# Two-layer modulated mixer with pooling, windowed attention, gates and convolutions

A Trainium2 kernel in Tile, and a series of changes to it. Each change is traced through the code, then its result is given.

Weights arrive as `w_raw` tiles, are split into `w_hi` and `w_lo`, and feed three matmul products per k block that accumulate in PSUM. In the attention part the generator `stream` computes the q, k and gate projections in single steps, while the n loop issues scores, transposes and values for 4 heads pairs of 4 blocks each. Engine order there is the order of the code, and secondary ACT and DVE work waits in the list `low`. `drain` emits entries of `low` from the front while `credit` is above zero, and `force(tag)` emits everything up to the last entry with that tag before a consumer needs it. Fills of the modulation rows enter only when `low` is empty, and slots in `w_raw`, `bo` and `ps_o` are freed by the queued readers.

## The inputs

The reference program's inputs, by name, type and shape:

~~~text
x_prompt: float32 [1, 128, 1024]
x_sample: float32 [1, 512, 1024]
cache_k: float32 [1, 1, 8, 128, 64]
cache_v: float32 [1, 1, 8, 128, 64]
c: float32 [1, 1024]
c_ctx: float32 [1024]
norm_g: float32 [2, 1024]
w_mod: float32 [2, 1024, 3072]
b_mod: float32 [2, 3072]
w_in_even: float32 [1, 1024, 3072]
w_pool: float32 [1, 4, 128, 128]
pool_scale: float32 [1, 512]
rpb: float32 [1, 8, 15, 31]
w_out_even: float32 [1, 1024, 1024]
w_in_odd: float32 [1, 1024, 3584]
conv_c: float32 [1, 3, 512]
conv_d: float32 [1, 31, 512]
conv_d_b: float32 [1, 512]
ln_g: float32 [1, 512]
ln_b: float32 [1, 512]
w_out_odd: float32 [1, 1024, 1024]
final_g: float32 [1024]
~~~

## The kernel

This version passes the check below. Parts that the changes do not touch are left out, as marked.

~~~python
from contextlib import ExitStack
from functools import partial
import numpy as np
import concourse.bacc as bacc
import concourse.bass as bass
import concourse.tile as tile
from concourse import mybir
from concourse.bass_utils import run_bass_kernel_spmd
from concourse.masks import make_identity
F32 = mybir.dt.float32
F32R = mybir.dt.float32r
BF16 = mybir.dt.bfloat16
AF = mybir.ActivationFunctionType
ALU = mybir.AluOpType
ET = mybir.EngineType
AX = mybir.AxisListType
P = 128
D = 1024
NK = 8
TP = 128
TS = 512
T = TP + TS
H0 = 384
PB = 128
HALVES = ((0, H0), (H0, T))
AHEAD = 2
FILL_P, FILL_V, FILL_O, FILL_A = (2, 1, 1, 1, 1, 1, 0, 1, 0), (2, 2, 2, 2), (1, 1), 14
GW = 64
ROWS = 8
NH = 8
HD = 64
EPS = 1e-6
NEG = -1e30
RB = 15 * 31
RBW = 576
STEPS = ((1, 2, 1), (1, 2, 1), (1, 2, 1), (1, 2, 1)) + ((1, 2, 1), (1, 2, 1), (1, 2, 1), (1, 1, 1)) * 2
STEPS += ((1, 1, 0), (1, 2, 0), (1, 1, 0), (1, 1, 1))
PADC = 15
TG = TP + PADC + TS + 1
UPAD = 8
SMALL = [
# ... lines 42 to 44 left out
OFF = {}
# ... lines 46 to 49 left out
NSMALL = _o
def build(nc, tc, ctx, a):
    V, S, G, PE = nc.vector, nc.scalar, nc.gpsimd, nc.tensor
    PS = bass.MemoryType.PSUM
    const = ctx.enter_context(tc.tile_pool(name="const", bufs=1))
    hpool = ctx.enter_context(tc.tile_pool(name="hpool", bufs=1))
    opool = ctx.enter_context(tc.tile_pool(name="opool", bufs=16))
    wpool = ctx.enter_context(tc.tile_pool(name="wpool", bufs=4))
    cond = const.tile([P, 2 * NK], F32, name="cond")
    small = const.tile([P, NSMALL], F32, name="small")
    def sm(name):
        lo, hi = OFF[name]
        return small[:, lo:hi]
    def view(t, off, dims):
        return bass.AP(tensor=t.tensor, offset=t.offset + off, ap=[list(t.ap[0])] + [list(d) for d in dims])
    def two(t, n):
        return t.rearrange("p (a b) -> p a b", b=n)
    conds = const.tile([P, NK, 32], F32, name="conds")
    G.memset(conds, 0.0)
    eps = const.tile([P, 1], F32, name="eps")
    G.memset(eps, EPS)
    eps2 = const.tile([P, 1], F32, name="eps2")
    ones = const.tile([P, P], F32, name="ones")
    G.memset(ones, 1.0 / D)
    warm = ones.bitcast(BF16)
    sel = const.tile([P, 4, P], F32, name="sel")
# ... lines 76 to 78 left out
    ident = const.tile([P, P], F32, name="ident")
    make_identity(nc, ident)
    fold = const.tile([P, 4], F32, name="fold")
    G.tensor_tensor(view(fold, 0, [[2, 2], [1, 2]]), view(ident, 0, [[32, 2], [1, 2]]), view(ident, 64, [[32, 2], [1, 2]]),
                    op=ALU.add)
    mod = [const.tile([P, 3, NK, 2], F32, name=f"mod{l}") for l in range(2)]
    hs = [const.tile([P, NK, 2], F32, name=f"hs{l}") for l in range(2)]
    h_hi = [hpool.tile([P, T], F32R, name=f"h_hi{k}") for k in range(NK)]
    h_lo = [hpool.tile([P, T], F32R, name=f"h_lo{k}") for k in range(NK)]
    def behind(op, prev):
        tc.add_manual_dep(op.ins, prev.ins.name,
                          mybir.DependencyInfo(mybir.DependencyClass.NoSync, mybir.DependencyReason.DATA), reason="order")
    pins = []
    roots = []
    def split(hi, lo, src):
        op = S.copy(hi, src)
        for prev in pins:
            behind(op, prev)
        V.tensor_tensor(lo, src, hi.bitcast(F32), op=ALU.subtract)
    def dma_w(src, eng=S):
        raw = wpool.tile([P, D], F32, name="w_raw", bufs=2)
        eng.dma_start(raw, src)
        return raw
    def split_w(raw):
        hi = wpool.tile([P, D], F32R, name="w_hi")
        lo = wpool.tile([P, D], F32R, name="w_lo")
        split(hi, lo, raw)
        return hi, lo
# ... lines 107 to 114 left out
    ready, live, pre = [], [], []
    def prefetch():
        while order and len(pre) < 2:
            pre.append(dma_w(order.pop(0), nc.sync))
    def ahead():
        while (order or pre) and len(live) + len(ready) < 4 and len(ready) < AHEAD:
            ready.append(split_w(pre.pop(0) if pre else dma_w(order.pop(0))))
    def next_w(free=0, more=True):
        del live[:free]
        ahead()
        live.append(ready.pop(0))
        if more:
            ahead()
        return live[-1]
    def ahead_behind(op):
        pins.append(op)
        ahead()
        pins.clear()
    def mm_k(ps, w, x_hi, x_lo, k, first, last, hs_=(0, 1)):
        hi, lo = w
        ks = slice(k * P, (k + 1) * P)
        trips = ((hi, x_hi), (hi, x_lo), (lo, x_hi))
        for i, (ww, xx) in enumerate(trips):
            for hf in hs_:
                t0, t1 = HALVES[hf]
                PE.matmul(ps[:, PB + t0:PB + t1], ww[:, ks], xx[k][:, t0:t1],
                          start=(first and i == 0), stop=(last and i == 2))
    def mtile(pool, x_hi, x_lo, more=True):
        w = next_w(len(live), more)
        ps = pool.tile([P, 1024], F32, name="mm")
        for k in range(NK):
            mm_k(ps, w, x_hi, x_lo, k, k == 0, k == NK - 1)
        return ps
    def full(ps):
        return ps[:, PB:PB + T]
    def ps_sample(ps):
        return view(ps, PB, [[384, 2], [1, 256]])
    def ps_prompt(ps):
        return ps[:, PB + 256:PB + 384]
    def tok_sample(t):
        return view(t, 0, [[384, 2], [1, 256]])
    SEGS = ((0, slice(256, 384)), (1, None))
    def seg_view(t, seg):
        return tok_sample(t) if seg is None else t[:, seg]
    def stat_add(stat, acc, n, on, first, last):
        w = n // 4
        for g in range(4):
            PE.matmul(stat[32 * g:32 * g + 32, 0:w], on[:, 0:32], acc[:, g * w:(g + 1) * w], start=first, stop=last,
                      tile_position=(0, 32 * g))
    def rsqrt_bcast(stat, rs, bc, n, scale=1.0):
        w = n // 4
        roots.append(S.activation(rs[:, 0:w], stat[:, 0:w], AF.Sqrt, bias=eps, scale=scale))
        op = V.reciprocal(rs[:, 0:w], rs[:, 0:w])
        for g in range(4):
            PE.matmul(bc(g, w), sel[:, g, :], rs[:, 0:w], start=True, stop=True)
        return op
    bm = [sm("b_mod").rearrange("p (l j k) -> p l j k", l=2, j=3)[:, l] for l in range(2)]
    ng = [sm("norm_g").rearrange("p (l k) -> p l k", l=2)[:, l] for l in range(2)]
    def mod_scale(l, k0, n):
        V.scalar_tensor_tensor(hs[l][:, k0:k0 + n, :], mod[l][:, 1, k0:k0 + n, :], 1.0,
                               ng[l][:, k0:k0 + n].unsqueeze(2).broadcast_to([P, n, 2]), op0=ALU.add, op1=ALU.mult)
    def make_h(l, k, xr, tmp):
        h = tmp.tile([P, T], F32, name="h32")
        for c, seg in SEGS:
            S.activation(seg_view(h, seg), seg_view(xr, seg), AF.Identity, bias=mod[l][:, 0, k, c:c + 1],
                         scale=hs[l][:, k, c:c + 1])
        S.copy(h_hi[k], h)
        return h
# ... lines 183 to 185 left out
    def silu_gb(ps, name):
        t = opool.tile([P, T], F32, name=name, tag="o")
        S.activation(t, full(ps), AF.Silu)
        return t
    def natural(t, mh):
        return view(t, 32 * mh, [[8, 4], [GW, 8], [1, 8]])
    def grouped(ps, mh):
        return view(ps, PB + 384 * mh, [[64, 4], [8, 8], [1, 8]])
    def silu_ga(ps, name):
        t = opool.tile([P, T], F32, name=name, tag="o")
        for mh in range(2):
            S.activation(natural(t, mh), grouped(ps, mh), AF.Silu)
        S.activation(t[:, TS:T], ps_prompt(ps), AF.Silu)
        return t
    modc = ExitStack()
    modp = modc.enter_context(tc.tile_pool(name="modp", bufs=2, side="right"))
    condb = modp.tile([P, 2, D], F32, name="condb", bufs=1)
    junk = modp.tile([P, D], BF16, name="junk", bufs=1)
# ... lines 204 to 207 left out
    def dma_wt():
        if len(wts) < len(todo):
            wt = modp.tile([P, D], F32, name="wt")
            nc.sync.dma_start(wt, a["w_modT"][todo[len(wts)]])
            wts.append(wt)
# ... lines 213 to 227 left out
    pmm = ctx.enter_context(tc.tile_pool(name="pmm", bufs=2, space=PS))
    with ExitStack() as st:
        sp = st.enter_context(tc.tile_pool(name="start", bufs=1))
        tmp = st.enter_context(tc.tile_pool(name="starttmp", bufs=2))
        pp = st.enter_context(tc.tile_pool(name="startps", bufs=1, space=PS))
        st.enter_context(tc.manual_schedule(engines={ET.PE, ET.Activation, ET.DVE, ET.SP}))
        wm_f = a["w_mod"]
        def load_mod(d, n=2):
            for j in range(n):
                t = tmp.tile([P, NK, P], F32, name="wm", bufs=11)
                nc.sync.dma_start(t.rearrange("p k n -> p (k n)"), wm_f[len(wms) % 2, d])
                wms.append(t)
        wms = []
        nc.sync.dma_start(cond, a["cond"])
        xk = [opool.tile([P, T], F32, name=f"x{k}", tag="o") for k in range(NK)]
# ... lines 243 to 249 left out
        def macc():
            return pp.tile([P, 512], F32, name="modacc", bufs=1)
        mtr = pp.tile([P, 512], F32, name="modtr", bufs=1)
        bc = pp.tile([P, 1024], F32, name="mm")
        def keep_warm(n):
            for _ in range(n):
                PE.matmul(bc[:, 0:256], warm[:, 0:P], warm, start=True, stop=True)
# ... lines 257 to 259 left out
        for k in range(NK):
            sq = tmp.tile([P, T], F32, name="sq", bufs=3)
# ... lines 262 to 265 left out
        rs = sp.tile([P, T // 4], F32, name="rs")
        r0 = opool.tile([P, T], F32, name="r0", tag="o")
# ... lines 268 to 271 left out
        def mod_rows(d):
            acc = macc()
            for k in range(NK):
                for j in range(2):
                    g = 2 * (k % 2) + j
                    PE.matmul(acc[32 * g:32 * g + 32, 0:P], conds[:, k, :], wms[2 * d + j][:, k, :],
                              start=(k < 2), stop=(k >= NK - 2), tile_position=(0, 32 * g))
            rows = tmp.tile([P, P], F32, name="mod_rows")
            V.tensor_copy(rows, acc[:, 0:P])
            return rows
        def mod_fin(d, rows):
            PE.matmul(mtr[:, 384:388], rows, fold, start=True, stop=True)
            V.tensor_tensor(mod[0][:, 0:2, d, :], two(mtr[:, 384:388], 2),
                            bm[0][:, 0:2, d].unsqueeze(2).broadcast_to([P, 2, 2]), op=ALU.add)
            mod_scale(0, d, 1)
        def xr(k):
            V.tensor_tensor(two(xk[k], 320), two(xk[k], 320), bc2 if k < 2 else two(r0, 320), op=ALU.mult)
        h32 = {}
        def hk(k):
            h32[k] = make_h(0, k, xk[k], tmp)
        def lo(k):
            V.tensor_tensor(h_lo[k], h32[k], h_hi[k].bitcast(F32), op=ALU.subtract)
        def warm_up(n):
            for _ in range(n):
                PE.matmul(mtr[:, 160:288], warm[:, 0:P], warm[:, 0:P], start=True, stop=True)
# ... lines 297 to 308 left out
        fps = [pmm.tile([P, 1024], F32, name="mm") for _ in range(2)]
        def mains(k, ts=(0, 1, 2)):
            for i in ts:
                mm_k(fps[i], first[i], h_hi, h_lo, k, k == 0, k == NK - 1)
# ... lines 313 to 327 left out
        fps.append(pp.tile([P, 1024], F32, name="mm"))
# ... lines 329 to 368 left out
    att = attc.enter_context(tc.tile_pool(name="att", bufs=2))
    ctxv = att.tile([P, 512], F32, name="ctxv", bufs=1)
    vt = att.tile([P, 5, 512], F32, name="vt", bufs=1)
    NB = 2
    bias = [att.tile([P, 1280], F32, name=f"bias{j}", bufs=1) for j in range(NB)]
    mps = ExitStack()
    ps_s = mps.enter_context(tc.tile_pool(name="ps_s", bufs=2, space=PS))
    ps_t = mps.enter_context(tc.tile_pool(name="ps_t", bufs=1, space=PS))
    ps_o = mps.enter_context(tc.tile_pool(name="ps_o", bufs=1, space=PS))
    mixc = ExitStack()
    mix = mixc.enter_context(tc.tile_pool(name="mix", bufs=2))
# ... lines 380 to 385 left out
    def load_raw(i, rows=range(8)):
        if rows[0] == 0:
            raw_b[:] = [att.tile([P, 2, 256], F32, name="raw_b", bufs=1)]
        t = raw_b[0]
        for r in rows:
            for m in range(2):
                p0 = 64 * m + 8 * r
                nc.sync.dma_start(t[p0:p0 + 8], bass.AP(
                    tensor=rf.tensor, offset=rf.offset + 2 * i * RBW + 31 * r + 8 * m + 24,
                    ap=[[1, 8], [RBW, 2], [1, 256]]))
    bs = [[t[:, 128:512], t[:, 512:896], t[:, 0:384], t[:, 896:1280]] for t in bias]
    def bias_inner(j):
        t = bias[j]
        ab = t[:, 128:384]
        G.tensor_tensor(view(ab, 0, [[64, 4], [8, 8], [1, 8]]), view(raw_b[0][:, j, :], 248, [[-8, 4], [-31, 8], [-1, 8]]),
                        view(sm("mask_i"), 0, [[8, 4], [0, 8], [1, 8]]), op=ALU.add)
        G.tensor_copy(view(t, 512, [[256, 2], [1, 128]]), two(ab, 128))
    def bias_edge(j):
        for s in range(2):
            G.tensor_scalar(view(bias[j], 896 + 256 * s, [[64, 2], [8, 8], [1, 8]]),
                            view(raw_b[0][:, j, :], 240, [[-8, 2], [-31, 8], [-1, 8]]), sm("mask_e")[:, s:s + 1], None,
                            op0=ALU.add)
    UW = UPAD + TS + UPAD + TP + UPAD
    U0, U1 = UPAD, UPAD + TS + UPAD
    wp = mix.tile([P, 4, P], F32, name="wp", bufs=1)
    nc.sync.dma_start(wp, a["w_pool"])
    def pool_mixer(g):
        half = (1, 2, 4, 8)[g]
        u = mix.tile([P, UW], F32, name="u", bufs=1)
        inv = mix.tile([P, T], F32, name="inv", bufs=1)
# ... lines 416 to 425 left out
        while w < 2 * half:
            nx = mix.tile([P, UW], F32, name="ub", bufs=2)
            V.tensor_tensor(nx[:, 0:UW - 2 * w + 1], cur[:, 0:UW - 2 * w + 1], cur[:, w:UW - w + 1], op=ALU.add)
            cur, w = nx, 2 * w
        p = mix.tile([P, T], F32, name="pp")
        for j, (c, seg) in enumerate(SEGS):
            o, n = ((U1, TP), (U0, TS))[j]
            pv, ivv = seg_view(p, seg), seg_view(inv, seg)
            wsum, uu = cur[:, o - half:o - half + n], u[:, o:o + n]
            if seg is None:
                wsum, uu = two(wsum, 256), two(uu, 256)
            V.tensor_tensor(pv, wsum, ivv, op=ALU.mult)
            V.tensor_tensor(pv, pv, uu, op=ALU.subtract)
        return p
    def pool_out(g, p):
        ps = pmm.tile([P, 1024], F32, name="mm")
        for t0, t1 in HALVES:
            PE.matmul(ps[:, PB + t0:PB + t1], wp[:, g, :], p[:, t0:t1], start=True, stop=True)
        ao = mix.tile([P, T], F32, name="ao", bufs=1)
        sc = sm("pool_scale")[:, g:g + 1]
        V.scalar_tensor_tensor(tok_sample(ao), ps_sample(ps), sc, two(ga[g][:, 0:TS], 256), op0=ALU.mult, op1=ALU.mult)
        V.scalar_tensor_tensor(ao[:, 256:384], ps_prompt(ps), sc, ga[g][:, TS:T], op0=ALU.mult, op1=ALU.mult)
        hi = opool.tile([P, T], F32R, name="o_hi", tag="o")
        lo = opool.tile([P, T], F32R, name="o_lo", tag="o")
        split(hi, lo, ao)
        o_hi[g], o_lo[g] = hi, lo
    o_hi = [None] * NK
    o_lo = [None] * NK
    fill_mod(FILL_P[0])
    pend = None
    for g in range(4):
        ga[g] = silu_ga(mtile(pmm, h_hi, h_lo), f"ga{g}")
        fill_mod(FILL_P[1 + 2 * g])
        p = pool_mixer(g)
        if pend:
            pool_out(*pend)
        pend = (g, p)
        if g == 1:
            load_raw(0)
        fill_mod(FILL_P[2 + 2 * g])
    vps = [ps_s.tile([P, 512], F32, name="ps_s") for _ in range(2)]
    vps += [ps_t.tile([P, 512], F32, name="ps_t"), ps_o.tile([P, 512], F32, name="ps_o")]
    vps.append(pmm.tile([P, 1024], F32, name="mm")[:, 0:512])
    vsl = [slice(0, 128), slice(128, 256), slice(384, 512), slice(512, 640), slice(256, 384)]
    for k2 in range(4):
        fill_mod(FILL_V[k2])
        hi, lo = next_w(len(live))
        for k in (2 * k2, 2 * k2 + 1):
            whi, wlo = (t[:, (k % 2) * 512:(k % 2) * 512 + 512] for t in (hi, lo))
            for c in range(5):
                for n, (xx, ww) in enumerate(((h_hi, whi), (h_hi, wlo), (h_lo, whi))):
                    PE.matmul(vps[c], xx[k][:, vsl[c]], ww, start=(k == 0 and n == 0), stop=(k == NK - 1 and n == 2))
        if k2 == 1:
            pool_out(*pend)
    for c in range(5):
        S.copy(vt[:, c, :], vps[c])
    nc.sync.dma_start(a["out_v"], vt[:, 4, :])
    nc.sync.dma_start(ctxv, a["cache_v"])
    mixc.close()
    atc = ExitStack()
    atp = atc.enter_context(tc.tile_pool(name="atp", bufs=2))
    HR = (slice(0, 64), slice(64, 128))
    st_ = [{} for _ in range(4)]
    kl = atp.tile([P, 2, T], F32R, name="kl", bufs=1)
    for hh in range(2):
        G.memset(kl[HR[1 - hh], hh, :].bitcast(F32), 0.0)
    def ctx_in(i):
        cs = atp.tile([P, 2, P], F32, name="ctxk", bufs=1)
        nc.sync.dma_start(cs, a["cache_k"][:, i])
        st_[i]["cs"] = cs
    low, credit = [], [-1.0, -6]
    def spend(act, dve):
        credit[0] -= act
        credit[1] -= dve
    def later(act, dve, fn, tag=None, front=False):
        low.insert(0 if front else len(low), (act, dve, fn, tag))
    def emit_low(n):
        act, dve, fn, _ = low.pop(n)
        spend(act, dve)
        fn()
    def force(tag):
        last = max([n for n, it in enumerate(low) if it[3] == tag], default=-1)
        for _ in range(last + 1):
            emit_low(0)
    def drain(us):
        for n in range(2):
            credit[n] = min(credit[n] + us, 1.0)
        while True:
            if not low and spare[0] > 0 and todo:
                spare[0] -= 1
                fill_later()
            if not low or credit[0 if low[0][0] else 1] <= 0:
                return
            emit_low(0)
    spare = [FILL_A]
    def fill_later():
        dma_wt()
        l, j, d = todo.pop(0)
        wt = wts.pop(0)
        def half(c):
            V.scalar_tensor_tensor(junk, wt, 1.0, condb[:, c, :], op0=ALU.mult, op1=ALU.mult,
                                   accum_out=mod[l][:, j, d, c:c + 1])
        def end():
            m = mod[l][:, j]
            V.tensor_tensor(m, m, bm[l][:, j].unsqueeze(2).broadcast_to([P, NK, 2]), op=ALU.add)
            if j == 1:
                mod_scale(l, 0, NK)
        for c in range(2):
            later(0, 1.26, partial(half, c))
        if d == NK - 1:
            later(0, 0.25, end)
    def split_later(hi, lo, src, tag, cost):
        later(cost[0], 0, lambda: S.copy(hi, src), tag)
        later(0, cost[1], lambda: V.tensor_tensor(lo, src, hi.bitcast(F32), op=ALU.subtract), tag)
    def next_w_later(free):
        del live[:free]
        force("w%d" % id(ready[0][0]))
        live.append(ready.pop(0))
        while (order or pre) and len(live) + len(ready) < 4 and len(ready) < AHEAD:
            raw = pre.pop(0) if pre else dma_w(order.pop(0), nc.sync)
            hi = wpool.tile([P, D], F32R, name="w_hi")
            lo = wpool.tile([P, D], F32R, name="w_lo")
            ready.append((hi, lo))
            tag = "w%d" % id(hi)
            split_later(hi, lo, raw, tag, (0.95, 1.14))
            later(0, 0.01, prefetch, tag)
        return live[-1]
    def k_in(i, ps):
        kh = atp.tile([P, 2, T], F32R, name="kh")
        k32 = atp.tile([P, TP], F32, name="k32", bufs=1)
        cs = st_[i]["cs"]
        def high(hh):
            hr, ot = HR[hh], HR[1 - hh]
            S.copy(tok_sample(kh[hr, hh, :]), ps_sample(ps[hr]))
            nc.sync.dma_start(tok_sample(kh[ot, hh, :]).bitcast(F32), tok_sample(kh[hr, hh, :]).bitcast(F32))
        def rest():
            S.copy(kh[:, :, 256:384], cs)
            S.copy(k32, ps_prompt(ps))
            nc.sync.dma_start(a["out_k"][i], k32)
        for hh in range(2):
            later(0.5, 0, partial(high, hh), "kh%d" % i)
        later(0.55, 0, rest, "kh%d" % i)
        st_[i].update(kh=kh, kps=ps, k32=k32)
    def k_lo(i):
        kh, ps, cs = (st_[i][n] for n in ("kh", "kps", "cs"))
        def low_part(hh):
            hr = HR[hh]
            V.tensor_tensor(tok_sample(kl[hr, hh, :]), ps_sample(ps[hr]), tok_sample(kh[hr, hh, :]).bitcast(F32),
                            op=ALU.subtract)
            V.tensor_tensor(kl[hr, hh, 256:384], cs[hr, hh], kh[hr, hh, 256:384].bitcast(F32), op=ALU.subtract)
        force("kh%d" % i)
        for hh in (1, 0):
            later(0, 0.85, partial(low_part, hh), "kl%d" % i, True)
    def q_in(i, ps, m):
        qq = atp.tile([P, 2, TS], F32R, name="qq")
        q32 = atp.tile([P, TP], F32, name="q32")
        pieces = [(hh, slice(o, o + 2 * n), view(ps[HR[hh]], PB + off, [[step, 2], [1, n]]), n)
                  for hh in range(2) for o, off, step, n in ((0, 64, 320, 192), (384, 0, 576, 64))]
        def high(hh, qs, src, n):
            S.activation(two(qq[HR[hh], hh, qs], n), src, AF.Copy, scale=0.125)
        def low_part(hh, qs, src, n):
            V.scalar_tensor_tensor(two(qq[HR[1 - hh], hh, qs], n), src, 0.125, two(qq[HR[hh], hh, qs].bitcast(F32), n),
                                   op0=ALU.mult, op1=ALU.subtract)
        for p in pieces:
            later(0.4 if p[3] > 64 else 0.2, 0, partial(high, *p), m)
        later(0.2, 0, lambda: S.activation(q32, ps_prompt(ps), AF.Copy, scale=0.125), m)
        for p in pieces:
            later(0, 0.47 if p[3] > 64 else 0.2, partial(low_part, *p), m)
        st_[i].update(qq=qq, q32=q32, pts={}, sns={})
    def scores(i, b):
        c = st_[i]
        sps = [ps_s.tile([P, 512], F32, name="ps_s") for _ in range(2)]
        for hh in range(2):
            qv = c["qq"][:, hh, 128 * b:128 * b + 128]
            for n, kk in enumerate((c["kh"], kl)):
                km = kk[:, hh, 128 * b:128 * b + 384] if b < 3 else view(kk[:, hh, :], 0, [[256, 3], [1, 128]])
                PE.matmul(sps[hh][:, 0:384], qv, km, start=(n == 0), stop=(n == 1))
        sns = []
        for hh in range(2):
            sn = atp.tile([P, 384], F32, name="sn", bufs=4)
            mx = atp.tile([P, 1], F32, name="mx", bufs=4)
            V.tensor_tensor_reduce(out=sn, in0=sps[hh][:, 0:384], in1=bs[hh][b], scale=-1.0, scalar=3e38,
                                   op0=ALU.add, op1=ALU.min, accum_out=mx)
            sume = atp.tile([P, 1], F32, name="sume", bufs=4)
            S.activation(sn, sn, AF.Exp, bias=mx, scale=-1.0, accum_out=sume)
            sns.append([sn, sume])
        spend(1.2, 0.96)
        c["sns"][b] = sns
    def norm(i, b):
        for it in st_[i]["sns"][b]:
            rc = atp.tile([P, 1], F32, name="rc", bufs=4)
            dg = atp.tile([P, P], F32, name="dg")
            V.reciprocal(rc, it[1])
            V.tensor_scalar(dg, ident, rc, None, op0=ALU.mult)
            it[1] = dg
        spend(0, 0.5)
    def prompt_scores(i):
        c = st_[i]
        mx = atp.tile([P, 2], F32, name="mx2")
        sume = atp.tile([P, 2], F32, name="sume2")
        sn = atp.tile([P, 256], F32, name="snp", tag="snp", bufs=1)
        s2 = two(sn, P)
        spp = [pool.tile([P, 512], F32, name=pool.name) for pool in (ps_s, ps_t)]
        for hh in range(2):
            PE.matmul(spp[hh][:, 0:P], c["q32"][HR[hh]], c["k32"][HR[hh]], start=True, stop=True)
            V.tensor_reduce(mx[:, hh:hh + 1], spp[hh][:, 0:P], axis=AX.X, op=ALU.max)
        V.tensor_scalar(mx, mx, -1.0, None, op0=ALU.mult)
        for hh in range(2):
            S.activation(s2[:, hh, :], spp[hh][:, 0:P], AF.Exp, bias=mx[:, hh:hh + 1], scale=1.0,
                         accum_out=sume[:, hh:hh + 1])
        rc = atp.tile([P, 2], F32, name="rc2")
        def scale():
            V.reciprocal(rc, sume)
            V.tensor_tensor(s2, s2, rc.unsqueeze(2).broadcast_to([P, 2, P]), op=ALU.mult)
        spend(0.8, 0.7)
        later(0, 0.4, scale, "snp%d" % i, True)
        c["snp"] = sn
    def flip(pool, sn, n, name="pt", dg=ident):
        tps = pool.tile([P, 512], F32, name=pool.name)
        for k in range(n):
            PE.matmul(tps[:, k * P:(k + 1) * P], sn[:, k * P:(k + 1) * P], dg, start=True, stop=True)
        pt = atp.tile([P, n * P], F32, name=name, tag="pt" if n == 3 else "snp", bufs=2 if n == 3 else 1)
        S.copy(pt, tps[:, 0:n * P])
        return pt
    def values(i, b):
        c = st_[i]
        if b == 0:
            c["po"] = ps_o.tile([P, 512], F32, name="ps_o")
        keys = ((0, 1, -1), (1, -1, 2), (-1, 2, 3), (0, -1, 3))[b]
        for n, k in enumerate(keys):
            for hh in range(2):
                h = 2 * i + hh
                vv = (ctxv if k < 0 else vt[:, k, :])[:, h * HD:(h + 1) * HD]
                PE.matmul(c["po"][HR[hh], b * P:(b + 1) * P], vv, c["pts"][b][hh][:, n * P:(n + 1) * P],
                          start=(n == 0), stop=(n == 2))
    def values_prompt(i):
        c = st_[i]
        pop = ps_s.tile([P, 512], F32, name="ps_s")
        for hh in range(2):
            h = 2 * i + hh
            PE.matmul(pop[HR[hh], 0:P], vt[:, 4, h * HD:(h + 1) * HD], c["ptp"][:, hh * P:(hh + 1) * P], start=True,
                      stop=True)
        popc = atp.tile([P, P], F32, name="popc", bufs=1)
        S.copy(popc, pop[:, 0:P])
        c["popc"] = popc
    def gate_b(i):
        c = st_[i]
        po = c["po"]
        bo = atp.tile([P, T], F32, name="bo", bufs=1)
        def half(rh):
            r0_ = 32 * rh
            for m0 in (1, 4):
                V.tensor_tensor(view(bo, 384 * rh + 8 * m0, [[8, 3], [GW, 4], [1, 8]]),
                                view(po, 64 * (m0 - 1) + r0_, [[64, 3], [8, 4], [1, 8]]),
                                view(gb[i], 64 * m0 + (128 if m0 > 3 else 0) + r0_, [[64, 3], [8, 4], [1, 8]]), op=ALU.mult)
            V.tensor_tensor(view(bo, 384 * rh, [[56, 2], [GW, 4], [1, 8]]),
                            view(po, 384 + r0_, [[64, 2], [8, 4], [1, 8]]),
                            view(gb[i], r0_, [[576, 2], [8, 4], [1, 8]]), op=ALU.mult)
        def end():
            V.tensor_tensor(bo[:, 256:384], c["popc"], gb[i][:, 256:384], op=ALU.mult)
            o_hi[4 + i] = opool.tile([P, T], F32R, name="o_hi", tag="o")
            o_lo[4 + i] = opool.tile([P, T], F32R, name="o_lo", tag="o")
        for rh in range(2):
            later(0, 0.48, partial(half, rh), "po")
        later(0, 0.2, end, "po")
        later(0.64, 0, lambda: S.copy(o_hi[4 + i], bo), "o%d" % i)
        later(0, 0.74, lambda: V.tensor_tensor(o_lo[4 + i], bo, o_hi[4 + i].bitcast(F32), op=ALU.subtract), "o%d" % i)
    def gb3_in(ps):
        gb[3] = opool.tile([P, T], F32, name="gb3", tag="o")
        S.copy(gb[3], full(ps))
    early = []
    def stream():
        m = 0
        def begin(free):
            nonlocal m
            w = next_w_later(free)
            force(m - 2)
            m += 1
            return w, pmm.tile([P, 1024], F32, name="mm")
        for i in range(4):
            for take in (q_in, k_in):
                w, ps = begin(len(live))
                if take is k_in:
                    ctx_in(i)
                for k in range(NK):
                    mm_k(ps, w, h_hi, h_lo, k, k == 0, k == NK - 1)
                    if k < NK - 1:
                        yield
                take(*((i, ps, m - 1) if take is q_in else (i, ps)))
                yield
        w, ps = begin(len(live))
        for k in range(NK):
            mm_k(ps, w, h_hi, h_lo, k, k == 0, k == NK - 1)
            if k < NK - 1:
                yield
        gb3_in(ps)
        yield
        live.clear()
        for n in range(2):
            w, ps = begin(0)
            early.append((w, ps))
            for k in range(NK - 1):
                if k > 3:
                    force("o%d" % (k - 4))
                mm_k(ps, w, o_hi, o_lo, k, k == 0, False)
                yield
    prefetch()
    with tc.manual_schedule(engines={ET.PE, ET.Activation, ET.DVE, ET.Pool, ET.SP}):
        work = stream()
        def feed(n):
            for _ in range(n):
                if next(work, StopIteration) is StopIteration:
                    drain(0.5)
                    return
                drain(0.75)
        def flips(n):
            i, b = divmod(n, 4)
            c = st_[i]
            if b == 1:
                force("snp%d" % i)
                c["ptp"] = flip(ps_s, c["snp"], 2, "ptp")
                spend(0.35, 0)
            c["pts"][b] = [flip(pool, sn, 3, dg=dg) for pool, (sn, dg) in zip((ps_t, ps_s), c["sns"][b])]
            spend(0.85, 0)
            drain(0.8)
        def outs(n):
            i, b = divmod(n, 4)
            if b == 1:
                values_prompt(i)
            if b == 0:
                force("po")
            values(i, b)
            if b == 3:
                gate_b(i)
            drain(0.6)
        for j in range(2):
            bias_inner(j)
            bias_edge(j)
        feed(16)
        k_lo(0)
        force("kl0")
        feed(6)
        for n in range(16):
            i, b = divmod(n, 4)
            if b == 0:
                force(2 * i)
                force("kl%d" % i)
            scores(i, b)
            if n == 15:
                S.activation(gb[3], gb[3], AF.Silu)
            if b == 3 and i < 3:
                k_lo(i + 1)
            drain(0.7)
            feed(STEPS[n][0])
            if n:
                flips(n - 1)
            norm(i, b)
            if i < 3 and b > 1:
                for j in range(2):
                    (bias_inner if b == 2 else bias_edge)(j)
            feed(STEPS[n][1] - (b == 1))
            if b == 1:
                prompt_scores(i)
                feed(1)
            if n:
                outs(n - 1)
            if i < 3 and b < 2:
                load_raw(i + 1, range(4 * b, 4 * b + 4))
            feed(STEPS[n][2])
        feed(1)
        flips(15)
        feed(2)
        spare[0] = 0
        outs(15)
        force("o3")
        feed(99)
        while low:
            emit_low(0)
        for w, ps in early:
            mm_k(ps, w, o_hi, o_lo, NK - 1, False, True)
        early = [ps for _, ps in early]
    by_hand.clear()
    atc.close()
    attc.close()
    mps.close()
    lp = ctx.enter_context(tc.tile_pool(name="lp", bufs=2))
    pl3 = ctx.enter_context(tc.tile_pool(name="pl3", bufs=1, space=PS))
    pst = ctx.enter_context(tc.tile_pool(name="pst", bufs=1, space=PS))
    class Rot:
        n = 1
        def tile(self, *args, **kw):
            self.n += 1
            return (pl3 if self.n % 3 == 2 else pmm).tile(*args, **kw)
    pl = Rot()
    x2 = [lp.tile([P, T], F32, name=f"x2_{k}", bufs=1) for k in range(NK)]
    def reload_x(m):
        t = lp.tile([P, TG], F32, name="xre", tag=f"cv{m % 4}", bufs=1)[:, 0:T]
        nc.sync.dma_start(t, a["xN"][:, m])
        return t
    accs = lp.tile([P, T], F32, name="sq_acc2", bufs=1)
    def finish(l, m, ps, res, hs_):
# ... lines 827 to 831 left out
        elif hs_[0] == 0:
            segs = tuple((c, ps[:, PB + a0:PB + a1], out[:, a0:a1], res[:, a0:a1]) for c, a0, a1 in ((0, 256, 384), (1, 0, 256)))
        else:
            segs = ((1, ps[:, PB + H0:PB + T], out[:, H0:T], res[:, H0:T]),)
        for c, p_, o_, r_ in segs:
            V.scalar_tensor_tensor(o_, p_, g[:, c:c + 1], r_, op0=ALU.mult, op1=ALU.add)
        t0, t1 = HALVES[hs_[0]][0], HALVES[hs_[-1]][1]
        if m == 0:
            S.activation(accs[:, t0:t1], out[:, t0:t1], AF.Square)
            return None
        sq = lp.tile([P, T], F32, name="sq2", tag="sq2")[:, t0:t1]
        if m == NK - 1:
# ... lines 844 to 846 left out
    def norm_half(hf, stat, sq, bc):
        t0, t1 = HALVES[hf]
        rs = lp.tile([P, 96], F32, name="rs2")
        stat_add(stat, sq, t1 - t0, ones, False, True)
        op = rsqrt_bcast(stat, rs, lambda g, w: bc[:, g * w:(g + 1) * w], t1 - t0)
        return bc[:, 0:t1 - t0], op
    NG = 3
    def out_proj(l, res_of, emit):
        if not early:
            live.clear()
            ws = [next_w() for _ in range(3)]
            early.extend(pl.tile([P, 1024], F32, name="mm") for _ in ws)
            for ks in (range(4), range(4, NK)):
                for w, ps in zip(ws, early):
                    for k in ks:
                        mm_k(ps, w, o_hi, o_lo, k, k == 0, k == NK - 1)
        for m in range(NK - NG):
            ps = early.pop(0) if early else mtile(pl, o_hi, o_lo)
            finish(l, m, ps, res_of(m), (0, 1))
            if l == 0 and m < len(FILL_O):
# ... lines 867 to 871 left out
        pss = [pl.tile([P, 1024], F32, name="mm") for _ in ms]
        later = []
        for hf, (t0, t1) in enumerate(HALVES):
            for n, m in enumerate(ms):
# ... lines 876 to 879 left out
                for k in range(NK):
                    mm_k(pss[n], ws[n], o_hi, o_lo, k, k == 0, k == NK - 1, (hf,))
                    if m == NK - 1 and k == 5:
                        stat = pst.tile([P, 512], F32, name="stat")
                        stat_add(stat, accs[:, t0:t1], t1 - t0, ones, True, False)
                last = finish(l, m, pss[n], res[n], (hf,))
            if l == 1 and hf == 1:
                spare = pl.tile([P, 1024], F32, name="mm")
# ... lines 888 to 890 left out
            else:
                bc = pst.tile([P, 512], F32, name="bc")
# ... lines 893 to 906 left out
    def emit_h(hf, bc):
        t0, t1 = HALVES[hf]
        def step(k):
            xr = lp.tile([P, H0], F32, name="xr2")
            segs = ((1, 0, 256), (0, 256, 384)) if hf == 0 else ((1, H0, T),)
            for c, a0, a1 in segs:
                b0, b1 = a0 - t0, a1 - t0
                V.scalar_tensor_tensor(xr[:, b0:b1], x2[k][:, a0:a1], hs[1][:, k, c:c + 1], bc[:, b0:b1],
                                       op0=ALU.mult, op1=ALU.mult)
            for c, a0, a1 in segs:
                S.activation(h_hi[k][:, a0:a1], xr[:, a0 - t0:a1 - t0], AF.Identity, bias=mod[1][:, 0, k, c:c + 1])
            for c, a0, a1 in segs:
                V.scalar_tensor_tensor(h_lo[k][:, a0:a1], xr[:, a0 - t0:a1 - t0], mod[1][:, 0, k, c:c + 1],
                                       h_hi[k][:, a0:a1].bitcast(F32), op0=ALU.add, op1=ALU.subtract)
# ... lines 921 to 923 left out
    GWD = TG + 2 * PADC
    fill_mod(99)
    modc.close()
    lq = ctx.enter_context(tc.tile_pool(name="lq", bufs=2))
    gl = [lq.tile([P, GWD], F32, name=f"gl{i}", bufs=1) for i in range(4)]
# ... lines 929 to 932 left out
    def glu(i, psb, psa):
        sg = lq.tile([P, T], F32, name="sg", tag="tmp")
        sig = S.activation(sg, full(psb), AF.Sigmoid)
        V.tensor_tensor(two(gl[i][:, PADC:PADC + TS], 256), ps_sample(psa), tok_sample(sg), op=ALU.mult)
        V.tensor_tensor(gl[i][:, G1:G1 + TP], ps_prompt(psa), sg[:, 256:384], op=ALU.mult)
        return sig
# ... lines 939 to 941 left out
    lps = [pl.tile([P, 1024], F32, name="mm") for _ in lead]
# ... lines 943 to 958 left out
    def put_o(j, t):
        o_hi[j] = opool.tile([P, T], F32R, name="o_hi", tag="o")
        o_lo[j] = opool.tile([P, T], F32R, name="o_lo", tag="o")
        split(o_hi[j], o_lo[j], t)
    CW = 1 + TS + 1 + TP + 1
    for i in range(4):
        psc = mtile(pl, h_hi, h_lo)
        cs = lq.tile([P, T], F32, name="cs", tag="tmp")
        S.copy(cs, full(psc))
        pc = lq.tile([P, CW], F32, name="pc", bufs=1)
# ... lines 969 to 973 left out
        c3 = lq.tile([P, CW - 2], F32, name="c3", bufs=1)
# ... lines 975 to 978 left out
        sgc = lq.tile([P, T], F32, name="sgc", tag="tmp")
        S.activation(sgc, full(psg), AF.Silu)
        psb = mtile(pl, h_hi, h_lo)
        co = lq.tile([P, T], F32, name="co", tag="tmp")
# ... lines 983 to 986 left out
    def gate_d(i):
        psg = mtile(pl, h_hi, h_lo)
        gd[i] = opool.tile([P, T], F32, name="gd", tag="o")
        S.activation(gd[i], full(psg), AF.Silu)
# ... lines 991 to 994 left out
    for i in range(4):
        z = lp.tile([P, TG], F32, name="cv", tag=f"cv{i}", bufs=1)
# ... lines 997 to 1000 left out
    GH = ((0, TG // 2), (TG // 2, TG))
    def total(name, parts):
        acc = lq.tile([P, TG], F32, name="lnacc", bufs=1)
        V.tensor_tensor(acc, parts[0], parts[1], op=ALU.add)
        V.tensor_tensor(acc, acc, parts[2], op=ALU.add)
        V.tensor_tensor(acc, acc, parts[3], op=ALU.add)
        return acc
    mu = total("mu", cv)
    sqs = [gl[i][:, 0:TG] for i in range(4)]
    for t0, t1 in GH:
        ps = pst.tile([P, 512], F32, name="bc")
# ... lines 1012 to 1017 left out
    for t0, t1 in GH:
        stat = pst.tile([P, 512], F32, name="stat")
        rs = lp.tile([P, 96], F32, name="rs2")
        bc = pst.tile([P, 512], F32, name="bc")
# ... lines 1022 to 1025 left out
    for i in range(4):
        zd = lq.tile([P, TG], F32, name="zd", tag="tmp")
        S.activation(zd, cv[i], AF.Silu, bias=sm("ln_b")[:, i:i + 1], scale=sm("ln_g")[:, i:i + 1])
        do = lq.tile([P, T], F32, name="do", tag="tmp")
# ... lines 1030 to 1032 left out
    def emit_y(hf, bc):
        t0, t1 = HALVES[hf]
        n = t1 - t0
        if hf == 0:
            ys = [lq.tile([P, 2, H0], F32, name="y", bufs=4) for _ in range(4)]
        else:
            ys = [two(lq.tile([P, GWD], F32, name="y1", tag=f"gl{i}", bufs=1)[:, 0:2 * n], n) for i in range(4)]
        def step(m):
            y = ys[m // 2]
            V.scalar_tensor_tensor(y[:, m % 2, 0:n], x2[m][:, t0:t1], sm("final_g")[:, m:m + 1], bc,
                                   op0=ALU.mult, op1=ALU.mult)
            if hf and m > NK - 3:
                (nc.sync if m % 2 else S).dma_start(a["out_y"][:, m, t0:t1], y[:, m % 2, 0:n])
            elif m % 2:
                nc.sync.dma_start(a["out_y"][:, m - 1:m + 1, t0:t1], y[:, :, 0:n])
        return [partial(step, m) for m in range(NK)]
    out_proj(1, lambda m: x2[m], emit_y)
def chunks(w):
    n = w.shape[1] // P
    return np.ascontiguousarray(w.reshape(NK, P, n, P).transpose(2, 1, 0, 3).reshape(n, P, D))
def vec(v):
    return v.reshape(-1, P).T
def kernel(x_prompt, x_sample, cache_k, cache_v, c, c_ctx, norm_g, w_mod, b_mod, w_in_even, w_pool, pool_scale,
           rpb, w_out_even, w_in_odd, conv_c, conv_d, conv_d_b, ln_g, ln_b, w_out_odd, final_g):
    A = {k: np.asarray(v) for k, v in locals().items()}
# ... lines 1058 to 1060 left out
    def chan(s):
        return np.ascontiguousarray(np.concatenate([s[:256], xp, s[256:]], axis=0).T.reshape(NK, P, T).transpose(1, 0, 2))
# ... lines 1063 to 1105 left out
    for n, v in arr.items():
        ins["in_" + n] = v
        aps[n] = nc.dram_tensor("in_" + n, v.shape, F32, kind="ExternalInput").ap()
    for n, s in (("y", (P, NK, T)), ("k", (4, P, TP)), ("v", (P, 512))):
        aps["out_" + n] = nc.dram_tensor("out_" + n, s, F32, kind="ExternalOutput").ap()
# ... lines 1111 to 1120 left out
~~~

## The check

Each version is built for the chip and then run in the instruction-level simulator with its race detector on. The run must end, and the outputs must be finite and agree with the reference within bounds. A version can fail by a data race (a PSUM bank conflict among them), a semaphore race, a deadlock, NaN or inf, wrong values, a read of memory that it has not written, or a refusal by the build. The simulator fills memory that was never written with NaN and refuses most reads of bytes that still belong to an earlier tile. Tile gives a tile its slot at its first write; tiles of one tag take their slots in the order in which the code first writes them, while other ready work may be reordered; a deadlock over slots is found when the kernel is built.

## Change 1, to the kernel above

~~~diff
--- before.py
+++ after.py
@@ -25,6 +25,7 @@
 HALVES = ((0, H0), (H0, T))
 AHEAD = 2
 FILL_P, FILL_V, FILL_O, FILL_A = (2, 1, 1, 1, 1, 1, 0, 1, 0), (2, 2, 2, 2), (1, 1), 14
+CAP = 0.7
 GW = 64
 ROWS = 8
 NH = 8
@@ -493,7 +494,7 @@
         cs = atp.tile([P, 2, P], F32, name="ctxk", bufs=1)
         nc.sync.dma_start(cs, a["cache_k"][:, i])
         st_[i]["cs"] = cs
-    low, credit = [], [-1.0, -6]
+    low, credit = [], [-1.0, -6.0]
     def spend(act, dve):
         credit[0] -= act
         credit[1] -= dve
@@ -504,17 +505,19 @@
         spend(act, dve)
         fn()
     def force(tag):
-        last = max([n for n, it in enumerate(low) if it[3] == tag], default=-1)
-        for _ in range(last + 1):
-            emit_low(0)
-    def drain(us):
+        while True:
+            n = next((n for n, it in enumerate(low) if it[3] == tag), None)
+            if n is None:
+                return
+            emit_low(n)
+    def drain(us, cap=9.0):
         for n in range(2):
             credit[n] = min(credit[n] + us, 1.0)
         while True:
             if not low and spare[0] > 0 and todo:
                 spare[0] -= 1
                 fill_later()
-            if not low or credit[0 if low[0][0] else 1] <= 0:
+            if not low or credit[0 if low[0][0] else 1] <= 0 or low[0][1] > cap:
                 return
             emit_low(0)
     spare = [FILL_A]
@@ -534,12 +537,11 @@
             later(0, 1.26, partial(half, c))
         if d == NK - 1:
             later(0, 0.25, end)
-    def split_later(hi, lo, src, tag, cost):
-        later(cost[0], 0, lambda: S.copy(hi, src), tag)
-        later(0, cost[1], lambda: V.tensor_tensor(lo, src, hi.bitcast(F32), op=ALU.subtract), tag)
     def next_w_later(free):
         del live[:free]
-        force("w%d" % id(ready[0][0]))
+        for hi, _ in ready:
+            force("w%d" % id(hi))
+        prefetch()
         live.append(ready.pop(0))
         while (order or pre) and len(live) + len(ready) < 4 and len(ready) < AHEAD:
             raw = pre.pop(0) if pre else dma_w(order.pop(0), nc.sync)
@@ -547,8 +549,8 @@
             lo = wpool.tile([P, D], F32R, name="w_lo")
             ready.append((hi, lo))
             tag = "w%d" % id(hi)
-            split_later(hi, lo, raw, tag, (0.95, 1.14))
-            later(0, 0.01, prefetch, tag)
+            later(0.95, 0, partial(S.copy, hi, raw), tag)
+            later(0, 0.01, partial(G.tensor_tensor, lo, raw, hi.bitcast(F32), op=ALU.subtract), tag)
         return live[-1]
     def k_in(i, ps):
         kh = atp.tile([P, 2, T], F32R, name="kh")
@@ -638,8 +640,7 @@
             V.reciprocal(rc, sume)
             V.tensor_tensor(s2, s2, rc.unsqueeze(2).broadcast_to([P, 2, P]), op=ALU.mult)
         spend(0.8, 0.7)
-        later(0, 0.4, scale, "snp%d" % i, True)
-        c["snp"] = sn
+        c["snp"], c["scale"] = sn, scale
     def flip(pool, sn, n, name="pt", dg=ident):
         tps = pool.tile([P, 512], F32, name=pool.name)
         for k in range(n):
@@ -685,11 +686,12 @@
             V.tensor_tensor(bo[:, 256:384], c["popc"], gb[i][:, 256:384], op=ALU.mult)
             o_hi[4 + i] = opool.tile([P, T], F32R, name="o_hi", tag="o")
             o_lo[4 + i] = opool.tile([P, T], F32R, name="o_lo", tag="o")
+        later(0, 0.2, end, "po", True)
         for rh in range(2):
-            later(0, 0.48, partial(half, rh), "po")
-        later(0, 0.2, end, "po")
+            later(0, 0.48, partial(half, rh), "po", True)
         later(0.64, 0, lambda: S.copy(o_hi[4 + i], bo), "o%d" % i)
-        later(0, 0.74, lambda: V.tensor_tensor(o_lo[4 + i], bo, o_hi[4 + i].bitcast(F32), op=ALU.subtract), "o%d" % i)
+        eng, us = (G, 0.01) if i < 3 else (V, 0.74)
+        later(0, us, lambda: eng.tensor_tensor(o_lo[4 + i], bo, o_hi[4 + i].bitcast(F32), op=ALU.subtract), "o%d" % i)
     def gb3_in(ps):
         gb[3] = opool.tile([P, T], F32, name="gb3", tag="o")
         S.copy(gb[3], full(ps))
@@ -726,23 +728,23 @@
             early.append((w, ps))
             for k in range(NK - 1):
                 if k > 3:
+                    force("po")
                     force("o%d" % (k - 4))
                 mm_k(ps, w, o_hi, o_lo, k, k == 0, False)
                 yield
     prefetch()
     with tc.manual_schedule(engines={ET.PE, ET.Activation, ET.DVE, ET.Pool, ET.SP}):
         work = stream()
-        def feed(n):
+        def feed(n, cap=9.0):
             for _ in range(n):
                 if next(work, StopIteration) is StopIteration:
                     drain(0.5)
                     return
-                drain(0.75)
+                drain(0.8, cap)
         def flips(n):
             i, b = divmod(n, 4)
             c = st_[i]
             if b == 1:
-                force("snp%d" % i)
                 c["ptp"] = flip(ps_s, c["snp"], 2, "ptp")
                 spend(0.35, 0)
             c["pts"][b] = [flip(pool, sn, 3, dg=dg) for pool, (sn, dg) in zip((ps_t, ps_s), c["sns"][b])]
@@ -757,22 +759,24 @@
             values(i, b)
             if b == 3:
                 gate_b(i)
-            drain(0.6)
+            drain(0.6, CAP)
         for j in range(2):
             bias_inner(j)
             bias_edge(j)
         feed(16)
         k_lo(0)
         force("kl0")
-        feed(6)
+        feed(4)
+        feed(2, CAP)
         for n in range(16):
             i, b = divmod(n, 4)
             if b == 0:
                 force(2 * i)
                 force("kl%d" % i)
             scores(i, b)
-            if n == 15:
-                S.activation(gb[3], gb[3], AF.Silu)
+            if b == 2:
+                st_[i]["scale"]()
+                spend(0, 0.4)
             if b == 3 and i < 3:
                 k_lo(i + 1)
             drain(0.7)
@@ -786,17 +790,20 @@
             feed(STEPS[n][1] - (b == 1))
             if b == 1:
                 prompt_scores(i)
-                feed(1)
+                feed(1, CAP)
             if n:
                 outs(n - 1)
             if i < 3 and b < 2:
                 load_raw(i + 1, range(4 * b, 4 * b + 4))
-            feed(STEPS[n][2])
+            feed(STEPS[n][2], CAP)
         feed(1)
+        spare[0] = 0
         flips(15)
+        S.activation(gb[3], gb[3], AF.Silu)
+        spend(2.0, 0)
         feed(2)
-        spare[0] = 0
         outs(15)
+        force("po")
         force("o3")
         feed(99)
         while low:
~~~

The change makes `force` emit only matching entries, moves most `lo` subtractions to GpSimd, queues `gate_b`'s "po" work at the front, and relocates `prefetch`, `scale` and the `gb[3]` Silu. Two things are to be checked: whether every reader of one `bo` is emitted before the next `gate_b` writes `bo`, and whether both readers of a `w_raw` are emitted before `prefetch` refills its slot.

`bo` has `bufs=1`, and `gate_b` is called at n = 4, 8, 12 and after the loop. Its two halves and `end` stand at the front of `low`; the two "o%d" readers go to the tail. Between the calls at n = 4 and n = 8 the drains add 20.4 to each credit. On ACT, scores, flips and prompt scores charge 9.35, and ahead of head 0's copy lie at most `q_in(2)` (1.4) and one weight (0.95). Followed entry by entry, the readers of heads 0, 1 and 2 have left `low` by n = 5, 9 and 13, so each `bo` is read before the next `half`.

`w_raw` has two slots. A call of `next_w_later` pops one raw and queues `S.copy` and the GpSimd subtraction under one tag. The next call forces the tags of all of `ready` and only then calls `prefetch()`. `pre` then holds one raw, so one load goes out, into the slot whose two reads are already emitted.

`scale` is called at b == 2 before `flips` reads `snp`, and the Silu precedes `outs(15)`.

Verdict: it passes the check.

Result: the version passed the check.

## Change 2, to the kernel above

~~~diff
--- before.py
+++ after.py
@@ -24,7 +24,7 @@
 PB = 128
 HALVES = ((0, H0), (H0, T))
 AHEAD = 2
-FILL_P, FILL_V, FILL_O, FILL_A = (2, 1, 1, 1, 1, 1, 0, 1, 0), (2, 2, 2, 2), (1, 1), 14
+FILL_P, FILL_V, FILL_O, FILL_A = (2, 1, 1, 1, 1, 1, 0, 1, 0), (2, 2, 2, 2), (1, 1), 0
 GW = 64
 ROWS = 8
 NH = 8
~~~

The change sets `FILL_A` to 0, so `drain` starts no modulation fills during attention and those entries stay in `todo`. Two things are to be checked: whether `mod[1][:, 0]` and `hs[1]` are complete before `emit_h` reads them, and whether the fills left for `fill_mod` finish `mod[1][:, 2]` before `finish` reads it for the second layer.

`FILL_P` sums to 8, `FILL_V` to 8, `FILL_A` was 14 and `FILL_O` sums to 2: 32 fills, four rows of `NK` = 8. `mod_fin` writes only `mod[0][:, 0:2]`, so the four rows are the layer-0 gate and the three rows of `mod[1]`. With `FILL_A` at 0, `spare[0]` is 0, `drain` never calls `fill_later`, and 8 + 8 + 2 = 18 fills precede `emit_h`. The layer-0 gate takes 8 of them, which leaves 10 for the 16 columns of rows 0 and 1 of `mod[1]`.

Six of those columns are still in `todo`, and the addition of `bm` to the unfinished row has not been issued. `emit_h` goes over all eight k and passes `bias=mod[1][:, 0, k, c:c + 1]` to `S.activation`. The late writes stand behind these reads in program order, so if row 0 is the unfinished one, the activation reads columns of `mod[1]` that hold nothing; were it row 1, `hs[1]` would be unwritten instead.

`mod[1][:, 2]` holds: `fill_mod(99)` empties `todo` before `out_proj(1, lambda m: x2[m], emit_y)`.

Verdict: it reads memory that it has not written, or goes out of bounds.

Result: the version read memory that it had not written, or went out of bounds.

~~~text
RuntimeError: Attempt to read data for sbuf tensor mod1_90 (id: 16) accessed memory that's uninitialized
~~~

## Change 3, to the kernel above

~~~diff
--- before.py
+++ after.py
@@ -722,22 +722,21 @@
         yield
         live.clear()
         for n in range(2):
-            w, ps = begin(0)
+            w = next_w(0)
+            prefetch()
+            ps = pmm.tile([P, 1024], F32, name="mm")
             early.append((w, ps))
             for k in range(NK - 1):
-                if k > 3:
-                    force("o%d" % (k - 4))
                 mm_k(ps, w, o_hi, o_lo, k, k == 0, False)
                 yield
     prefetch()
     with tc.manual_schedule(engines={ET.PE, ET.Activation, ET.DVE, ET.Pool, ET.SP}):
+        by_hand.append(1)
         work = stream()
         def feed(n):
             for _ in range(n):
                 if next(work, StopIteration) is StopIteration:
-                    drain(0.5)
                     return
-                drain(0.75)
         def flips(n):
             i, b = divmod(n, 4)
             c = st_[i]
~~~

The change takes the two early output-projection weights through `next_w`, drops the `force` of "o%d" entries there, removes `drain` from `feed`, and appends to `by_hand`. Two things are to be checked: whether the queued splits writing each early `w_hi` and `w_lo` are emitted before `mm_k` reads them, and whether `o_hi[4]` to `o_hi[6]` and their `o_lo` are allocated and written before `mm_k` reads them.

The first early weight is queued before "kh3" and the second before `gate_b(2)`'s "po"; `force` flushes both, at n = 11 and 13, before `mm_k` reads them.

`o_hi[6]` and `o_lo[6]` are allocated at n = 13, but no `force` reaches their writes before k = 6 reads them, a second fault. The build stops earlier, over the drains taken out of `feed`. `k_lo(0)` charges ACT 4.85; the remaining drains give 2.1 per n against 2.05 for scores and flips. ACT credit stays negative, as does DVE credit, which `k_lo(0)` and `force("kl0")` take from -6 to -11.34, so `low` moves only by `force`.

At n = 2 a forced `prefetch` finds `pre` empty and loads two raws, R and S, for both `w_raw` slots. R's splits are queued behind "kh1". At n = 3 `k_lo(1)` forces "kh1", and a `prefetch` ahead of it asks for a third raw. That load waits on the SP queue for R's readers, emitted only at n = 5, by `force("po")`. Behind it on SP is the `kh[ot, hh, :]` copy that `scores(1, 0)` needs at n = 4. ACT and DVE stand at those scores, with R's splits behind them: the circle is closed.

Verdict: it deadlocks.

Result: the version deadlocked.

~~~text
DeadlockException: Deadlock detected!
Tile wt_3257 (needed by I-3258, InstDMACopy from kernel.py::211) is waiting for a slot of tag 'wt' (without tag= or offset=, a tile's tag is its name) of pool 'modp' (bufs=2); all of that tag's slots are held by wt_1536, wt_3246.
Tile w_raw_2053 (needed by I-2054, InstDMACopy from kernel.py::100) is waiting for a slot of tag 'w_raw' (without tag= or offset=, a tile's tag is its name) of pool 'wpool' (bufs=2); all of that tag's slots are held by w_raw_1996, w_raw_1998.
If the tiles on a line above must be live at the same time, raise bufs= for their tag or give some of them another tag.
  line 1110, in kernel: with tile.TileContext(nc) as tc, ExitStack() as ctx:
~~~

## Change 4, on top of change 1

~~~diff
--- before.py
+++ after.py
@@ -790,20 +790,17 @@
             feed(STEPS[n][1] - (b == 1))
             if b == 1:
                 prompt_scores(i)
-                feed(1, CAP)
+                feed(1)
             if n:
                 outs(n - 1)
             if i < 3 and b < 2:
                 load_raw(i + 1, range(4 * b, 4 * b + 4))
-            feed(STEPS[n][2], CAP)
+            feed(STEPS[n][2])
         feed(1)
+        flips(15)
+        feed(2)
         spare[0] = 0
-        flips(15)
-        S.activation(gb[3], gb[3], AF.Silu)
-        spend(2.0, 0)
-        feed(2)
         outs(15)
-        force("po")
         force("o3")
         feed(99)
         while low:
~~~

The change drops the `CAP` arguments from two `feed` calls, moves `spare[0] = 0` after `feed(2)`, and deletes the Silu on `gb[3]`, its `spend`, and the final `force("po")`. Two things are to be checked: whether `gb[3]` holds its Silu before `gate_b(3)`'s closures read it, and whether the "po" entries that write `bo` and allocate `o_hi[7]` are emitted before `force("o3")` uses them.

In the version it starts from, `gb3_in` writes `gb[3]` with `S.copy(gb[3], full(ps))`, a plain copy of the projection. The only activation on that tile was `S.activation(gb[3], gb[3], AF.Silu)` after `flips(15)`. The change deletes it and puts no other in its place. `gate_b(3)` then multiplies `po` and `popc` by `gb[3]` in `half` and `end`, so `bo` carries attention times the raw gate value x where it needs Silu(x). It enters `o_hi[7]` and `o_lo[7]`, for sample columns and prompt columns 256 to 384 alike.

The "po" entries cost 0.48, 0.48 and 0.2 and stand at the front of `low`. By then the 14 fills of `spare` are used up and no DVE charge above 0.01 follows `norm(3, 3)`, so `drain(0.6, CAP)` in `outs(15)` starts with `credit[1]` at its ceiling 1.0. The steps 1.0, 0.52 and 0.04 are all positive, so `end` is emitted too and `o_hi[7]` exists when `force("o3")` uses it.

That order holds, but every output token receives a wrong block 7 through the first output projection.

Verdict: it gives wrong values.

Result: the version gave wrong values.

~~~text
output 0 (1, 128, 1024): relative error 1.947e-01 (under 2e-2 is asked for); farthest at (0, 112, 475): 28.52238655090332 for 12.426970481872559
output 1 (1, 512, 1024): relative error 3.393e-01 (under 2e-2 is asked for); farthest at (0, 502, 476): 18.3319034576416 for 47.89034652709961
output 2 (1, 1, 8, 128, 64): relative error 2.244e-06 (under 2e-2 is asked for); farthest at (0, 0, 0, 27, 59): -10.7898530960083 for -10.789918899536133
output 3 (1, 1, 8, 128, 64): relative error 2.278e-06 (under 2e-2 is asked for); farthest at (0, 0, 5, 69, 40): -11.514115333557129 for -11.514190673828125
~~~

## Change 5, on top of change 1

~~~diff
--- before.py
+++ after.py
@@ -766,17 +766,15 @@
         feed(16)
         k_lo(0)
         force("kl0")
-        feed(4)
-        feed(2, CAP)
+        feed(6)
         for n in range(16):
             i, b = divmod(n, 4)
             if b == 0:
                 force(2 * i)
                 force("kl%d" % i)
             scores(i, b)
-            if b == 2:
-                st_[i]["scale"]()
-                spend(0, 0.4)
+            if n == 15:
+                S.activation(gb[3], gb[3], AF.Silu)
             if b == 3 and i < 3:
                 k_lo(i + 1)
             drain(0.7)
~~~

The change merges two `feed` calls into `feed(6)`, replaces the `scale` call at `b == 2` with a Silu on `gb[3]` at `n == 15`, and keeps the code after the loop. Two things are to be checked: whether `snp` is multiplied by the reciprocal of `sume2` before `flip` reads it, and whether `gb[3]` receives Silu exactly once before `gate_b(3)`'s closures read it.

In the version it starts from, `prompt_scores` writes `exp` values into `snp` and their sums into `sume2`, and stores the closure with `c["snp"], c["scale"] = sn, scale`. `scale` holds both the reciprocal of `sume` and the multiplication of `s2` by it. It is no longer queued in `low`; its one call was `st_[i]["scale"]()` at b == 2. With that line gone nothing calls it. `flips` at b == 1 transposes `snp` as it stands, `values_prompt` multiplies it by `vt[:, 4, ...]`, and `popc` holds a weighted sum that was never divided by its row total. `end` carries this into prompt columns 256 to 384 for all four i.

`gb[3]` is written by `gb3_in` at n = 13. The new line applies Silu in place at n = 15, and the kept line after `flips(15)` applies it again. `gate_b(3)`, called in `outs(15)`, therefore reads Silu(Silu(x)) in `half` and `end`.

Nothing waits or collides here; merging the feeds changes only when fills are emitted. The prompt output is wrong from both faults, and the sample output from the second Silu.

Verdict: it gives wrong values.

Result: the version gave wrong values.

~~~text
output 0 (1, 128, 1024): relative error 1.725e-01 (under 2e-2 is asked for); farthest at (0, 112, 355): 31.63543701171875 for 13.792887687683105
output 1 (1, 512, 1024): relative error 2.453e-02 (under 2e-2 is asked for); farthest at (0, 36, 217): 3.412825107574463 for 1.2400128841400146
output 2 (1, 1, 8, 128, 64): relative error 2.244e-06 (under 2e-2 is asked for); farthest at (0, 0, 0, 27, 59): -10.7898530960083 for -10.789918899536133
output 3 (1, 1, 8, 128, 64): relative error 2.278e-06 (under 2e-2 is asked for); farthest at (0, 0, 5, 69, 40): -11.514115333557129 for -11.514190673828125
~~~
